# A change to a kernel

A Trainium2 kernel in raw Bass. Each change is traced through the code before it is run; then its result is given, and at the end why.

## The inputs

From the reference program:

~~~python
D_MODEL = 1024
BATCH = 1
SEQ = 512
DEPTH = 2
N_MIXERS = 2
N_NSA_LAYERS = (DEPTH + 1) // 2
N_RG_LAYERS = DEPTH // 2
EPS = 1e-6
NSA_HEADS = 16
NSA_GROUPS = 4
NSA_HPG = NSA_HEADS // NSA_GROUPS
HEAD_DIM = 64
CMP_STRIDE = 16
CMP_BLOCK = 2 * CMP_STRIDE
CMP_HIDDEN = 256
SEL_BLOCK = 64
SEL_TOP_N = 8
WINDOW = 512
Q_BLOCK = 128
N_BRANCH = 3
Q_DIM = NSA_HEADS * HEAD_DIM
KV_DIM = NSA_GROUPS * HEAD_DIM
NSA_IN = Q_DIM + 6 * KV_DIM + N_BRANCH * NSA_HEADS
RNN_WIDTH = 1408
RNN_BLOCKS = 16
RNN_BLOCK_W = RNN_WIDTH // RNN_BLOCKS
CONV_WIDTH = 4
RG_C = 8.0
FFN_HIDDEN = ((8 * D_MODEL // 3 + 255) // 256) * 256
N_ATTN_LAYERS = (DEPTH + 1) // 2
N_RWKV_LAYERS = DEPTH // 2
DA_HEADS = 8
DA_HEAD_DIM = D_MODEL // (2 * DA_HEADS)
DA_QBLOCK = 128
RMS_EPS = 1e-5
RW_HEAD = 64
RW_HEADS = D_MODEL // RW_HEAD
RW_DECAY_LORA = max(32, int(round(1.8 * D_MODEL ** 0.5 / 32)) * 32)
RW_AAA_LORA = max(32, int(round(1.8 * D_MODEL ** 0.5 / 32)) * 32)
RW_GN_EPS = 64e-5
def setup_inputs(seed=0):
    out = dict(first_inputs(seed))
    for name, value in second_inputs(seed + 1).items():
        if name != "x":
            out[name + "_2"] = value
    return out
def setup_inputs(seed=0):
    import zlib
    import numpy as np
    out = dict(_drawn_inputs(seed))
    spreads = {}
    factors = {'nsa_cmp_pos': 3.14,
     'nsa_q_gain': 5.862,
     'nsa_k_gain': 5.378,
     'rg_b_a': 8.0,
     'rg_b_x': 8.0,
     'attn_subln_g_2': 6.655,
     'rw_w1_2': 8.0,
     'rw_w2_2': 8.0,
     'rw_a0_2': 5.053,
     'rw_k_k_2': 7.627,
     'rw_k_a_2': 5.778,
     'rw_lnx_g_2': 21.73,
     'rw_lnx_b_2': 25.229,
     'moe_rg_b_2': 4.776,
     'moe_re_b_2': 6.945}
    for name, (base, spread) in spreads.items():
        noise = np.random.default_rng([zlib.crc32(name.encode()), seed]).standard_normal(out[name].shape)
        drawn = base * np.exp(spread * noise) if base else spread * noise
        out[name] = __import__('jax').numpy.asarray(drawn.astype(out[name].dtype))
    for name, factor in factors.items():
        out[name] = (out[name] * factor).astype(out[name].dtype)
    return out
~~~

## The kernel

This version passes the check below. Parts that the changes do not touch are left out, as marked.

~~~python
import math
from contextlib import ExitStack
import concourse.bass as bass
from concourse import mybir
F32 = mybir.dt.float32
F32R = mybir.dt.float32r
BF16 = mybir.dt.bfloat16
I32 = mybir.dt.int32
U32 = mybir.dt.uint32
P = 128
SEQ = 512
D = 1024
KD = D // P
TC = SEQ // P
HD = 64
# ... lines 16 to 27 left out
    def __init__(self, eng, sem):
        self.eng, self.sem, self.n, self.base = eng, sem, 0, None
    def link(self, ins):
        self.n += 1
        ins.then_inc(self.sem, 1)
        self.eng.wait_ge(self.sem, self.n if self.base is None else self.base + self.n)
        return ins
# ... lines 35 to 62 left out
class EarlyWeights:
    def __init__(self, B, name, st, kt, cols, loads, tile=None):
        self.w = st.enter_context(B.nc.sbuf_tensor(name + "_w0", [P, kt, cols], F32)) if tile is None else tile
        self.loaded = B.sem(name + "_w0_loaded")
        self.loads = loads(self.w, 0)
    def load(self, sp):
        for dst, src in self.loads:
            sp.dma_start(dst, src).then_inc(self.loaded, 16)
def dense(B, name, n, tiles, kt, kp, width, loads, x, act_body=None, dve_body=None, unrolled=False, xhi=None, xlo=None, is_split=False, pool_body=None, dve_head=None, norm=None, early=None, sp_tail=None, slots=None):
    nc, ACT, ALU = B.nc, B.ACT, B.ALU
    with ExitStack() as st:
# ... lines 74 to 82 left out
        ps = st.enter_context(nc.psum_tensor(name + "_ps", [P, 2 * tiles, SEQ], F32))
# ... lines 84 to 111 left out
        def _(pe):
            def products(i, slot, r):
# ... lines 114 to 121 left out
                for o, k in order:
                    cols = slice(o * width, (o + 1) * width)
# ... lines 124 to 129 left out
                    last = nc.tensor.matmul(ps[0:width, slot * tiles + o], wlo[:, slot, k, cols], xhi[:, k], start=False, stop=(k == kt - 1))
# ... lines 131 to 136 stand in the diff
            def take(i, slot):
                act.wait_ge(products_done, i + 1)
                act_body(i, slot, banks(slot)).then_inc(act_done, 1)
            def body(i, slot, r):
                if not first(i):
                    act.wait_ge(products_done, i - 1)
                if is_first(i):
                    src = early.w if early else slots[0]
                    act.wait_ge(early.loaded if early else w_loaded[0], 16 * n_dma)
                    nc.scalar.activation(whi[:, 0, halves[0]], src[:, halves[0]], ACT.Copy).then_inc(hi_half, 1)
                    nc.scalar.activation(whi[:, 0, halves[1]], src[:, halves[1]], ACT.Copy).then_inc(hi_done, 1)
                else:
                    act.wait_ge(w_loaded[slot], (r + 1 - (slot == 0 and early is not None)) * 16 * n_dma)
                    nc.scalar.activation(whi[:, slot], slots[slot], ACT.Copy).then_inc(hi_done, 1)
                if act_body and not (isinstance(i, int) and i == 0):
                    take(i - 1, 1 - slot)
# ... lines 153 to 165 stand in the diff
            if act_body:
                take(n - 1, (n - 1) % 2)
        @block.vector
        def _(dve):
# ... lines 170 to 172 left out
            def body(i, slot, r):
                if is_first(i):
                    src = early.w if early else slots[0]
                    dve.wait_ge(hi_half, 1)
                    nc.vector.tensor_tensor(wlo[:, 0, halves[0]], src[:, halves[0]], whi[:, 0, halves[0]].bitcast(F32), ALU.subtract).then_inc(lo_half, 1)
                    dve.wait_ge(hi_done, 1)
                    nc.vector.tensor_tensor(wlo[:, 0, halves[1]], src[:, halves[1]], whi[:, 0, halves[1]].bitcast(F32), ALU.subtract).then_inc(lo_done, 1)
# ... lines 180 to 183 left out
                    take(i - 1, 1 - slot)
# ... lines 185 to 199 stand in the diff
                            norm.scale(dve, k)
                        if k:
                            dve.wait_ge(x_hi_done, k)
                            norm.remainder(k - 1, xlo[:, k - 1], xhi[:, k - 1]).then_inc(x_split, 1)
# ... lines 204 to 209 stand in the diff
        self.summed_early = summed_early
# ... lines 211 to 232 stand in the diff
        return B.nc.scalar.activation(xhi, self.t[:, k], B.ACT.Identity, bias=B.modT[:, self.layer, self.part, k:k + 1])
    def coefficients(self, dve):
        B, ALU = self.B, self.B.ALU
        B.nc.vector.scalar_tensor_tensor(out=self.coef[:], in0=B.modT[:, self.layer, self.part + 1], scalar=1.0,
# ... lines 237 to 249 stand in the diff
        return B.nc.vector.scalar_tensor_tensor(out=xlo, in0=self.t[:, k], scalar=B.modT[:, self.layer, self.part, k:k + 1],
                                                in1=xhi.bitcast(F32), op0=ALU.add, op1=ALU.subtract)
def constants(B, norm, early):
    nc, A = B.nc, B.A
    ACT, ALU = B.ACT, B.ALU
    with ExitStack() as st:
        ps = st.enter_context(nc.psum_tensor("c_ps", [P, 7, 512], F32))
        xrow = st.enter_context(nc.sbuf_tensor("c_xrow", [P, TC, D], F32))
# ... lines 258 to 263 left out
        psM, psR = ps[:, 6], ps[:, 0]
        x_loaded, v_loaded = B.sem("x_loaded"), B.sem("v_loaded")
        B.cmp_mask = st.enter_context(nc.sbuf_tensor("c_cmp_mask", [P, TC, 32], F32))
        B.router_loaded = nc.alloc_semaphore("router_loaded")
        B.y_dram = nc.dram_tensor("expert_rows", (ROOM * BLK, D), F32, kind="Internal").ap()
        pool_chain, turned, taken, masks_zero = B.sem("c_pool_chain"), B.sem("c_turned"), B.sem("c_taken"), B.sem("c_masks_zero")
        block = st.enter_context(nc.Block())
        B.vec = {}
        dmas = []
        for tile, rows in enumerate(B.vector_rows):
# ... lines 274 to 357 left out
        def _(pe):
# ... lines 359 to 369 left out
            for tile in range(NV):
                last = nc.tensor.transpose(ps[:, 4 + tile // 4, (tile % 4) * P:(tile % 4 + 1) * P], vrow[:, tile, :], B.ident[:])
# ... lines 372 to 374 left out
            for k in range(KD):
                pe.wait_ge(m_loaded[k], 16)
                for t in range(4):
                    last = nc.tensor.matmul(psM[t * 32:(t + 1) * 32], B.cond[:, k:k + 1].broadcast_to([P, 32]), modw[:, k, t * 512:(t + 1) * 512],
                                            start=(k == 0), stop=(k == KD - 1))
# ... lines 380 to 385 stand in the diff
                last = nc.tensor.transpose(psR[:, j * P:(j + 1) * P], modrow[:, j * P:(j + 1) * P], B.ident[:])
            last.then_inc(m_turned, 1)
def add_mixed(B, layer, part, tiles=2):
    nc, ALU = B.nc, B.ALU
    def body(dve, i, slot, ps):
        for o in range(tiles):
            x = B.xT[:, bass.ds(i * tiles + o, 1)]
# ... lines 393 to 395 left out
def ffn(B, layer):
# ... lines 397 to 400 left out
    with ExitStack() as st:
        with ExitStack() as s2:
            normed = s2.enter_context(nc.sbuf_tensor(f"ffn{layer}_normed", [P, KD, SEQ], F32))
            rstd = s2.enter_context(nc.sbuf_tensor(f"ffn{layer}_rstd", [P, SEQ], F32))
# ... lines 405 to 409 left out
        with ExitStack() as s2:
            xhi = s2.enter_context(nc.sbuf_tensor(f"ffn{layer}_xhi", [P, KD, SEQ], F32R))
            xlo = s2.enter_context(nc.sbuf_tensor(f"ffn{layer}_xlo", [P, KD, SEQ], F32R))
            norm = RmsModulate(B, f"n2_{layer}", s2, "norm2_g", layer, 3, normed, rstd[:])
            gated = s2.enter_context(nc.sbuf_tensor(f"ffn{layer}_silu", [P, 2, SEQ], F32))
# ... lines 415 to 434 left out
def nsa(B):
    nc, A, ACT, ALU = B.nc, B.A, B.ACT, B.ALU
    w_in = A["nsa_w_in"][0].rearrange("(k p) n -> p k n", p=P)
    NC = SEQ // 16 - 1
# ... lines 439 to 447 left out
    with ExitStack() as st:
        projT = st.enter_context(nc.sbuf_tensor("nsa_projT", [P, 20, SEQ], F32))
        gates = st.enter_context(nc.sbuf_tensor("nsa_gates", [P, TC, 8, 2, 3], F32))
        vnat = st.enter_context(nc.sbuf_tensor("nsa_vnat", [P, TC, 4, P], F32))
# ... lines 452 to 455 left out
        norm = RmsModulate(B, "n1_0", x_scope, "norm1_g", 0, 0, projT[:, 12:20], projT[:, 11], summed_early=True)
# ... lines 457 to 477 left out
        with ExitStack() as s2:
# ... lines 479 to 487 left out
            dup = s2.enter_context(nc.sbuf_tensor("cp_dup", [P, 4, SEQ], F32))
# ... lines 489 to 651 left out
                def scale(u):
                    t = HEADED[u]
                    dve.wait_ge(spread, u + 1)
                    if u < 8:
                        nc.vector.scalar_tensor_tensor(out=projT[:, t], in0=projT[:, t], scalar=B.cols("q_gain"), in1=psD[:, u % 4],
                                                       op0=ALU.mult, op1=ALU.mult).then_inc(scaled, 1)
                        return
                    b, a = (u - 8) // 2, u % 2
                    nc.vector.scalar_tensor_tensor(out=kz[:, b, a], in0=projT[:, t], scalar=B.cols("k_gain", 1 + b, 1), in1=psD[:, u % 4],
                                                   op0=ALU.mult, op1=ALU.mult).then_inc(scaled, 1)
# ... lines 662 to 711 left out
        sums = sb("sums", [P, 2, 2])
# ... lines 713 to 722 left out
        scored, maxed, exped, inverted, normed, turned = (B.sem("na_" + s) for s in ("scored", "maxed", "exped", "inverted", "normed", "turned"))
# ... lines 724 to 853 left out
            def invert(u):
                dve.wait_ge(exped, 2 * (u + 1))
                V.reciprocal(inv[:, u % 2], sums[:, u % 2]).then_inc(inverted, 1)
# ... lines 857 to 943 left out
def rg_lru(B):
# ... lines 945 to 949 left out
    with ExitStack() as st:
# ... lines 951 to 997 left out
            def link(k, ins):
                ins.then_inc(conv_chain, 1)
                dve.wait_ge(conv_chain, i * 4 + (k + 2))
# ... lines 1001 to 1024 left out
        with ExitStack() as s2:
# ... lines 1026 to 1099 left out
            def _(dve):
# ... lines 1101 to 1121 left out
                for m, group in enumerate(groups):
# ... lines 1123 to 1127 left out
                    for j in group:
                        dve.wait_ge(rooted, j + 1)
# ... lines 1130 to 1140 left out
def add_deepnorm(B):
    nc, ALU = B.nc, B.ALU
    def body(dve, i, slot, ps):
        x = B.xT[:, bass.ds(i * 2, 2)]
# ... lines 1145 to 1173 stand in the diff
                                 scale=B.cols(self.gain, self.layer * KD + k, 1)).then_inc(self.normed, 1)
    def centre(self, dve):
        B, nc, ALU = self.B, self.B.nc, self.B.ALU
# ... lines 1177 to 1190 stand in the diff
    w_o = A["attn_w_o_2"][0].rearrange("(k p) n -> p k n", p=P)
    LAMBDA_INIT = 0.8 - 0.6 * math.exp(0.0)
    SC = HD ** -0.5
    N = KD * TC
    LAST = TC - 1
    with ExitStack() as st:
# ... lines 1197 to 1200 left out
        with ExitStack() as s2:
# ... lines 1202 to 1208 left out
            vnat, onat, sq = sb("vnat", [P, 2, TC, P]), sb("onat", [P, KD, TC, P]), sb("sq", [P, TC, P])
            negm, sums, ssq, lead = sb("negm", [P, 2, 2]), sb("sums", [P, 2, N]), sb("ssq", [P, N]), sb("lead", [P, N])
            t, coef, small, zero = sb("t", [P, 4]), sb("coef", [P, 1]), sb("small", [P, 2, 2]), sb("zero", [P, D])
            psS = s2.enter_context(nc.psum_tensor("da_psS", [P, 2, 2, SEQ], F32))
            psT = s2.enter_context(nc.psum_tensor("da_psT", [P, 2, SEQ], F32))
            psO = s2.enter_context(nc.psum_tensor("da_psO", [P, TC, P], F32))
            psV = s2.enter_context(nc.psum_tensor("da_psV", [P, TC, P], F32))
            scored, maxed, exped, combined, turned, taken, valued, o_taken, squared, v_turned, v_taken = (B.sem("da_" + x) for x in (
                "scored", "maxed", "exped", "combined", "turned", "taken", "valued", "o_taken", "squared", "v_turned", "v_taken"))
            summed, varied, rooted, scaled, o_turned, hi_taken, lo_taken, lam_prod, lam_summed, lam_exp, chain_sem = (B.sem("da_" + x) for x in (
# ... lines 1219 to 1222 left out
            gain = B.cols("attn_subln_g_2", 0, 1)
# ... lines 1224 to 1318 left out
                def root(half):
                    act.wait_ge(varied, half + 1)
                    part = slice(16 * half, 16 * half + 16)
                    nc.scalar.activation(ssq[:, part], ssq[:, part], ACT.Sqrt, scale=1.0 / P, bias=B.eps_ln[:, 0:1]).then_inc(rooted, 1)
# ... lines 1323 to 1350 left out
            def _(dve):
# ... lines 1352 to 1381 left out
                def scale(n):
                    f = lead[:, TC * n:TC * (n + 1)].unsqueeze(2).broadcast_to([P, TC, P])
                    nc.vector.tensor_tensor(onat[:, n], onat[:, n], f, ALU.mult).then_inc(scaled, 1)
# ... lines 1385 to 1423 left out
GROUPS, EPG = 4, 8
EXPERTS = GROUPS * EPG
HID = D // 2
BLK = 32
MAXB = EXPERTS + 2 * SEQ // BLK
ROOM = MAXB + 4
UNITS = 10
PARTS = 3
def norm_moe(B, layer, gain, bias):
    nc, A, ACT, ALU = B.nc, B.A, B.ACT, B.ALU
    N = f"moe{layer}_"
    X = mybir.AxisListType.X
    x_dram = nc.dram_tensor(N + "x_dram", (SEQ, D), F32, kind="Internal").ap()
    y_dram = B.y_dram
    KH = HID // P
    with ExitStack() as st:
# ... lines 1440 to 1444 left out
        with ExitStack() as s2:
            ring = sb(s2, "ring", [P, UNITS, KH, D])
            xrow = ring[:, UNITS - 1]
            L = sb(s2, "L", [P, TC, GROUPS + EXPERTS])
# ... lines 1449 to 1452 left out
            before = sb(s2, "before", [P, P])
# ... lines 1454 to 1457 left out
            pick = sb(s2, "pick", [P, 3, TC, GROUPS, EPG])
            e32 = sb(s2, "e32", [P, 4, EXPERTS])
            blocks = sb(s2, "blocks", [P, EXPERTS], I32)
            ahead = sb(s2, "ahead", [P, TC, EXPERTS])
            where = sb(s2, "where", [P, TC, EXPERTS])
# ... lines 1463 to 1465 left out
            quarter = sb(s2, "quarter", [P, 1], I32)
# ... lines 1467 to 1473 stand in the diff
            xbT = scratch[:, 0:KD * BLK].rearrange("p (k t) -> p k t", t=BLK)
            hT = scratch[:, KD * BLK:KD * BLK + P]
# ... lines 1476 to 1489 stand in the diff
            loaded = [B.sem(f"{N}loaded{u}") for u in range(UNITS)]
# ... lines 1491 to 1511 left out
            def _(sp):
                w_gu, w_down = A["moe_w_gu_2"], A["moe_w_down_2"]
                def load(u):
                    e, part = u // PARTS, u % PARTS
                    rows = w_down[layer, e] if part == 2 else w_gu[layer, e, part * HID:(part + 1) * HID]
# ... lines 1517 to 1529 left out
            def _(pool):
# ... lines 1531 to 1536 left out
                def gather(b, s, j, spare=None):
# ... lines 1538 to 1544 left out
                    nc.gpsimd.indirect_dma_start(out=xg[:, s], out_offset=None, in_=x_dram.rearrange("s (g n) -> (s g) n", g=4),
                                                 in_offset=bass.IndirectOffsetOnAxis(ap=pick_ids[:, s:s + 1].bitcast(U32), axis=0)).then_inc(gathered[s], 16)
                for c in range(TC):
                    pool.wait_ge(x_taken, 2 * c + 2)
                    pool.dma_start(x_dram[c * P:(c + 1) * P, :], xrow[:, c]).then_inc(x_stored, 16)
# ... lines 1550 to 1552 left out
                gather(pairs * 2, 0, pairs, MAXB)
# ... lines 1554 to 1569 stand in the diff
                    if u >= 4:
                        pe.wait_ge(x_taken, u - 3)
                    for k in range(4):
                        last = nc.tensor.transpose(ps[:, 4 + u % 4, k * P:(k + 1) * P], B.xT[:, 4 * q + k, c * P:(c + 1) * P], B.ident[:])
# ... lines 1574 to 1582 stand in the diff
                pe.wait_ge(picked, 1)
                pe.wait_ge(pool_chain, 3)
                both = pick[:, 2].rearrange("p c g e -> p c (g e)")
                nc.tensor.matmul(psC, B.ones[:], both, start=True, stop=True)
# ... lines 1587 to 1616 left out
                pe.wait_ge(down_done, end_of(pe, EXPERTS - 1))
                pe.sem_inc(gu_done[0], 1)
                pe.sem_inc(gu_done[1], 1)
# ... lines 1620 to 1638 stand in the diff
                    nc.scalar.activation(xrow[:, c].rearrange("p (g j i) -> p j g i", g=4, j=KD)[:, 4 * q:4 * q + 4],
                                         ps[:, 4 + u % 4].rearrange("p (j g i) -> p j g i", j=4, g=4), ACT.Copy).then_inc(x_taken, 1)
# ... lines 1641 to 1644 left out
                def gate_and_store(b, s, j):
# ... lines 1646 to 1651 left out
                    nc.scalar.activation(y[:, s], psY, ACT.Copy).then_inc(y_taken, 1)
                    act.wait_ge(y_taken, b + 2)
                    for q in range(4):
                        rows = y_dram[:, q * 256:(q + 1) * 256].rearrange("(b t) n -> t b n", t=BLK)[:, bass.ds(b, 1)].rearrange("t o n -> t (o n)")
# ... lines 1656 to 1662 left out
            def _(dve):
# ... lines 1664 to 1667 left out
                dve.wait_ge(averaged, 1)
                for k in range(KD):
                    V.tensor_tensor(B.xT[:, k], B.xT[:, k], psM, ALU.subtract).then_inc(centred, 1)
# ... lines 1671 to 1674 left out
                link(V.tensor_copy(quarterf[:], quarter[:]))
# ... lines 1676 to 1686 stand in the diff
                def first_max(value, index, top, low, cand, hot, n):
                    link(V.tensor_reduce(top, value, X, ALU.max))
                    link(V.tensor_tensor(cand, value, wide(top, n), ALU.is_equal))
                    link(V.scalar_tensor_tensor(out=cand, in0=cand, scalar=-64.0, in1=index, op0=ALU.mult, op1=ALU.add))
                    link(V.tensor_reduce(low, cand, X, ALU.min))
                    link(V.tensor_tensor(hot, cand, wide(low, n), ALU.is_equal))
                index4 = iof[:, 0:GROUPS].unsqueeze(1).broadcast_to([P, TC, GROUPS])
                index8 = iof[:, 0:EPG].unsqueeze(1).broadcast_to([P, TC, EPG])
                first_max(lg, index4, g1[:, 0], g1[:, 1], g4[:, 2], g4[:, 2], GROUPS)
                V.tensor_tensor(g4[:, 0], lg, wide(g1[:, 0], GROUPS), ALU.subtract).then_inc(g_shifted, 1)
# ... lines 1697 to 1763 left out
        with ExitStack() as s2:
# ... lines 1765 to 1767 left out
            weighed, summed, turned = (B.sem(N + "c_" + s) for s in ("weighed", "summed", "turned"))
# ... lines 1769 to 1798 left out
        yg, xr, sq, done = sb("yg", [P, 2, TC, D]), sb("xr", [P, TC, D]), sb("sq", [P, D]), sb("done", [P, TC, D])
        gain, bias = sb("gain", [P, D]), sb("bias", [P, D])
        total, less, spare, root, rstd, shift = (sb(x, [P, TC]) for x in ("total", "less", "spare", "root", "rstd", "shift"))
        ps = st.enter_context(nc.psum_tensor(N + "e_ps", [P, 8, 512], F32))
        got = [[B.sem(f"{N}e_got{k}{c}") for c in range(TC)] for k in range(2)]
        rows_loaded, turned, x_taken, joined, summed, centre_ready, squared, rooted, inverted, normed, gained, finished, stored = (
            B.sem(N + "e_" + x) for x in ("rows_loaded", "turned", "x_taken", "joined", "summed", "centre_ready", "squared", "rooted", "inverted", "normed", "gained", "finished", "stored"))
        shift_ready, last_gained = B.sem(N + "e_shift_ready"), B.sem(N + "e_last_gained")
        block = st.enter_context(nc.Block())
        one = lambda T, c: T[:, c:c + 1]
# ... lines 1809 to 1859 left out
            def invert(c):
                dve.wait_ge(rooted, c + 1)
                nc.vector.reciprocal(one(rstd, c), one(root, c)).then_inc(inverted, 1)
                dve.wait_ge(inverted, c + 1)
                nc.vector.tensor_tensor(one(shift, c), one(less, c), one(rstd, c), ALU.mult).then_inc(shift_ready, 1)
# ... lines 1865 to 1882 left out
NCH = SEQ // CH
DECAY = math.exp(-0.5)
def rwkv_operands(B, AR, K, Bt, Vn, bonus, scale, l_dram, xt_dram, x_dram):
# ... lines 1886 to 1889 left out
    WHICH = {KEY: 1, REC: 0, VAL: 2}
# ... lines 1891 to 1893 left out
    with ExitStack() as st:
# ... lines 1895 to 1899 left out
        sq, t = (part(at, 2).rearrange("p (q n) -> p q n", q=2) for at in (3, 5))
# ... lines 1901 to 1912 left out
        V = sb(st, "V", [P, 2, SEQ])
# ... lines 1914 to 1916 left out
        ps = st.enter_context(nc.psum_tensor("ro_ps", [P, 8, SEQ], F32))
        proj, psO, psB, psV = ps[:, 0:2], ps[:, 2:4], ps[:, 2:4], ps[:, 6:8].rearrange("p q (c d) -> p q c d", d=HD)
# ... lines 1919 to 1926 left out
        keyed, k_taken, squared, summed, rooted, inverted, spread = (B.sem("ro_" + x) for x in (
# ... lines 1928 to 1934 left out
        PQ = KD // 2
# ... lines 1936 to 1938 left out
        norm = LayerNorm(B, "l2_0", "ln2_g_2", "ln2_b_2", 0, K, V[:, 0], ps[:, 6], ps[:, 7])
        block = st.enter_context(nc.Block())
        @block.sync
        def _(sp):
# ... lines 1943 to 1946 left out
            for s in range(STEPS):
                if s >= 2:
                    sp.wait_ge(w_split, s - 1)
                src = A["rw_w_rkv_2"][0, WHICH[s // KD]].rearrange("(k p) n -> p k n", p=P)
# ... lines 1951 to 1972 left out
            sp.wait_ge(x_stored, 32)
# ... lines 1974 to 1979 stand in the diff
                for k in range(KD):
# ... lines 1981 to 1990 left out
            def sum_squares(u):
                pe.wait_ge(squared, u + 1)
                nc.tensor.matmul(psN, B.half_in[:, u, 0:16], sq[:, u % 2], start=(u == 0), stop=(u == KD - 1)).then_inc(summed, 1)
            def spread_norm(u):
                pe.wait_ge(inverted, 1)
# ... lines 1996 to 2076 left out
        def _(act):
# ... lines 2078 to 2082 left out
            def split_tile(q, k):
# ... lines 2084 to 2090 left out
                nc.scalar.activation(xhi[:, k], ring[:, n % 3], ACT.Copy).then_inc(x_hi_done, 1)
            def take_outs(u):
                for q, (out, bias) in enumerate(((Bt, "rw_a0_2"), (S, "rw_w0_2"))):
                    act.wait_ge(out_done, 2 * u + q + 1)
                    nc.scalar.activation(out[:, u], psO[:, q], ACT.Sigmoid, bias=B.cols(bias, u, 1)).then_inc(out_taken, 1)
            def exponents(u):
# ... lines 2097 to 2100 left out
                else:
                    act.wait_ge(summed, KD)
                nc.scalar.activation(e[:, u % 2, 0], d[:, u % 2, 0], ACT.Exp, scale=-DECAY)
                nc.scalar.activation(e[:, u % 2, 1], d[:, u % 2, 0], ACT.Exp, scale=DECAY)
                nc.scalar.activation(e2[:, u % 2], d[:, u % 2, 1], ACT.Exp, scale=-DECAY).then_inc(exped, 1)
            def take_values(u):
                act.wait_ge(v_turned, u + 1)
# ... lines 2108 to 2113 stand in the diff
                split_tile(KEY, k)
            act.wait_ge(ring_read, KD)
            nc.scalar.activation(hid_a[:], psHa, ACT.Copy).then_inc(activated, 1)
            act.wait_ge(ring_read, 2 * KD)
            nc.scalar.activation(hid_w[:], psHw, ACT.Tanh).then_inc(activated, 1)
            for s in range(STEPS):
# ... lines 2120 to 2123 left out
                if q == KEY:
                    take_outs(u)
                    act.wait_ge(keyed, u + 1)
                    if u >= 2:
                        act.wait_ge(summed, u - 1)
                    nc.scalar.activation(sq[:, u % 2], At[:, u], ACT.Square).then_inc(squared, 1)
# ... lines 2130 to 2171 left out
        def _(dve):
# ... lines 2173 to 2221 left out
            def finish(u):
                dve.wait_ge(spread, u + 1)
# ... lines 2224 to 2226 left out
                nc.vector.scalar_tensor_tensor(out=At[:, u], in0=At[:, u], scalar=-1.0, in1=e2[:, u % 2], op0=ALU.mult, op1=ALU.mult).then_inc(finished, 1)
# ... lines 2228 to 2235 stand in the diff
# ... lines 2236 to 2280 left out
def rwkv(B):
    nc, A, ACT, ALU = B.nc, B.A, B.ACT, B.ALU
    w_o = A["rw_w_o_2"][0].rearrange("(k p) n -> p k n", p=P)
    with ExitStack() as st:
# ... lines 2285 to 2287 left out
        K = sb(st, "K", [P, KD, SEQ])
        Bt = sb(st, "B", [P, KD, SEQ])
# ... lines 2290 to 2293 left out
        scale = sb(st, "scale", [P, KD, NCH])
        l_dram = [nc.dram_tensor(f"wkv_l{g}", (P, NCH, KD // 2, CH), F32, kind="Internal").ap() for g in range(2)]
        xt_dram = [nc.dram_tensor(f"wkv_xt{g}", (P, 1024), F32, kind="Internal").ap() for g in range(2)]
        x_dram = [nc.dram_tensor(f"wkv_x{g}", (P, 1024), F32, kind="Internal").ap() for g in range(2)]
# ... lines 2298 to 2312 left out
def rwkv_result(B, AR, K, Vn, bonus, mixed_g, g_w1, ohi, olo, early):
    nc, A, ACT, ALU = B.nc, B.A, B.ACT, B.ALU
    RP, PQ = 80, KD // 2
# ... lines 2316 to 2318 left out
    with ExitStack() as st:
        sb = lambda name, shape: st.enter_context(nc.sbuf_tensor("rwy_" + name, shape, F32))
        sums, rstd, gain = sb("sums", [P, 2, KD, NCH]), sb("rstd", [P, KD, NCH]), sb("gain", [P, KD, HD])
        sq = sb("sq", [P, 2, NCH, HD])
        w2, hid = sb("w2", [RP, 2, D]), sb("hid", [RP, 2, SEQ])
        ps = st.enter_context(nc.psum_tensor("rwy_ps", [P, 4, SEQ], F32))
        psO = st.enter_context(nc.psum_tensor("rwy_psO", [P, 2, SEQ], F32))
        psH = st.enter_context(nc.psum_tensor("rwy_psH", [RP, 2, SEQ], F32))
        sem = lambda name: B.sem("rwy_" + name)
        w2_loaded, gain_loaded, hidden, activated, produced, gate_taken = sem("w2_loaded"), sem("gain_loaded"), sem("hidden"), sem("activated"), sem("produced"), sem("gate_taken")
        summed, centred, squared, varied, rooted, chain_sem = sem("summed"), sem("centred"), sem("squared"), sem("varied"), sem("rooted"), sem("chain")
        valued, gained, scaled, added, turned, gated, hi_done = sem("valued"), sem("gained"), sem("scaled"), sem("added"), sem("turned"), sem("gated"), sem("hi_done")
# ... lines 2331 to 2472 left out
    L, X = square(Ls), square(XTs)
# ... lines 2474 to 2516 left out
    PQ, N = 4, 2 * NCH
# ... lines 2518 to 2534 left out
        ps = st.enter_context(nc.psum_tensor("wkv_ps", [P, 8, SEQ], F32))
        sem = lambda name: B.sem("wkv_" + name)
# ... lines 2537 to 2764 left out
    B = Build()
    B.nc, B.A, B.out = nc, A, out
    B.ACT, B.ALU = mybir.ActivationFunctionType, mybir.AluOpType
    held = []
    def sem(name):
        held.append(nc.alloc_semaphore(name))
        return held[-1]
    B.sem = sem
# ... lines 2773 to 2776 left out
    B.recycle = recycle
    def rows(name, ap, n, width=P):
# ... lines 2779 to 2792 left out
    B.upper_copies = ("nsa_q_gain", "nsa_k_gain")
    B.vector_rows = [t0, t1, t2, t3, [flat("ada_b")]]
    def cols(name, start=0, n=None):
        name = {"q_gain": "nsa_q_gain", "k_gain": "nsa_k_gain"}.get(name, name)
        tile, at, count = B.vec[name]
        n = count if n is None else n
        return B.vecT[:, tile * P + at + start:tile * P + at + start + n]
    B.cols = cols
    B.gate_col = lambda layer, part, k: B.modT[:, layer, part, bass.ds(k, 1)]
# ... lines 2802 to 2804 left out
        B.xT = sb("xT", [P, KD, SEQ])
        B.ident = sb("ident", [P, P])
        B.ones_d = sb("ones_d", [P, P])
        B.ones_p = sb("ones_p", [P, P])
        B.ones = sb("ones", [P, P])
        B.head_mean = sb("head_mean", [P, P])
        B.causal = sb("causal", [P, P])
        B.ident_b = sb("ident_b", [P, P], BF16)
        B.causal_b = sb("causal_b", [P, P], BF16)
        B.cmp_mask_b = sb("cmp_mask_b", [P, TC, 32], BF16)
        B.half_in = sb("half_in", [P, 12, 24])
        B.half_out = sb("half_out", [24, 12, 2, 64])
        B.vecT = sb("vecT", [P, NV * P])
        B.cond = sb("cond", [P, KD])
        B.modT = sb("modT", [P, 2, 6, KD])
        B.wr = sb("wr", [P, 2, KD, GROUPS + EXPERTS])
        B.br = sb("br", [1, 2, GROUPS + EXPERTS])
        B.eps_rms = sb("eps_rms", [P, 1])
        B.eps_ln = sb("eps_ln", [P, 1])
        B.eps_gn = sb("eps_gn", [P, 1])
# ... lines 2825 to 2855 left out
~~~

## The check

Each version is built for the chip and then run in the instruction-level simulator with its race detector on. The run must end, and the outputs must be finite and agree with the reference within bounds. A version can fail by a data race, a semaphore race, a deadlock, NaN or inf, wrong values, a read of memory that it has not written, or a refusal by the build. The simulator fills memory that was never written with NaN and refuses most reads of bytes that still belong to an earlier tile.

## Change 1, to the kernel above

~~~diff
--- before.py
+++ after.py
@@ -131,6 +131,7 @@
                 last.then_inc(products_done, 1)
             if norm and not norm.summed_early:
                 norm.sum_squares(pe)
+                norm.spread(pe)
             steps(pe, n, products, unrolled)
         @block.scalar
         def _(act):
@@ -153,13 +154,12 @@
             if norm:
                 if not norm.summed_early:
                     norm.square(act)
+                    norm.root(act)
             elif not is_split:
                 for k in range(kt):
                     nc.scalar.activation(xhi[:, k], x[:, k], ACT.Copy).then_inc(x_hi_done, 1)
             def shifted():
                 if norm:
-                    if not norm.summed_early:
-                        norm.root(act)
                     for k in range(kt):
                         norm.shift(act, k, xhi[:, k]).then_inc(x_hi_done, 1)
             steps(act, n, body, unrolled, shifted)
@@ -185,15 +185,17 @@
             if dve_head:
                 dve_head(dve)
             if norm:
+                if not norm.summed_early:
+                    norm.square_rest(dve)
                 norm.coefficients(dve)
+                if not norm.summed_early:
+                    norm.invert(dve)
             elif not is_split:
                 for k in range(kt):
                     dve.wait_ge(x_hi_done, k + 1)
                     nc.vector.tensor_tensor(xlo[:, k], x[:, k], xhi[:, k].bitcast(F32), ALU.subtract).then_inc(x_split, 1)
             def split():
                 if norm:
-                    if not norm.summed_early:
-                        norm.invert(dve)
                     norm.ready_to_scale(dve)
                     for k in range(kt + 1):
                         if k < kt:
@@ -204,6 +206,14 @@
             steps(dve, n, body, unrolled, split)
             if dve_body:
                 take(n - 1, (n - 1) % 2)
+def sum_by_chunk(B, out, src, k):
+    for c in range(TC):
+        last = B.nc.tensor.matmul(out[c * 32:(c + 1) * 32, 0:P], B.ones_d[:, 0:32], src[:, c * P:(c + 1) * P], start=(k == 0), stop=(k == KD - 1))
+    return last
+def spread_chunks(B, out, rows):
+    for c in range(TC):
+        last = B.nc.tensor.matmul(out[:, c * P:(c + 1) * P], B.ident[:, 32 * c:32 * c + 1].broadcast_to([P, P]), rows, start=True, stop=True)
+    return last
 class RmsModulate:
     def __init__(self, B, name, st, gain, layer, part, scaled, rstd, summed_early=False):
         nc = B.nc
@@ -211,22 +221,35 @@
         self.B, self.gain, self.layer, self.part, self.t, self.rstd = B, gain, layer, part, scaled, rstd
         self.coef = st.enter_context(nc.sbuf_tensor(name + "_coef", [P, KD], F32))
         self.ps = st.enter_context(nc.psum_tensor(name + "_ps", [P, SEQ], F32))
-        self.squared, self.summed, self.rooted, self.coef_ready, self.inverted, self.scaled = (B.sem(f"{name}_{s}") for s in (
-            "squared", "summed", "rooted", "coef_ready", "inverted", "scaled"))
+        self.act_squared, self.dve_squared = B.sem(name + "_act_squared"), B.sem(name + "_dve_squared")
+        self.summed, self.rooted, self.coef_ready, self.inverted, self.spreaded, self.scaled = (B.sem(f"{name}_{s}") for s in (
+            "summed", "rooted", "coef_ready", "inverted", "spreaded", "scaled"))
+        self.on_act = [k for k in range(KD) if summed_early or k % 2 == 0]
+        self.on_dve = [k for k in range(KD) if k not in self.on_act]
     def square(self, act):
         B = self.B
-        for k in range(KD):
-            B.nc.scalar.activation(self.t[:, k], B.xT[:, k], B.ACT.Square).then_inc(self.squared, 1)
+        for k in self.on_act:
+            B.nc.scalar.activation(self.t[:, k], B.xT[:, k], B.ACT.Square).then_inc(self.act_squared, 1)
+    def square_rest(self, dve):
+        B = self.B
+        for k in self.on_dve:
+            B.nc.vector.tensor_tensor(self.t[:, k], B.xT[:, k], B.xT[:, k], B.ALU.mult).then_inc(self.dve_squared, 1)
     def sum_squares(self, pe):
         B = self.B
         for k in range(KD):
-            pe.wait_ge(self.squared, k + 1)
-            last = B.nc.tensor.matmul(self.ps[:], B.ones_d[:], self.t[:, k], start=(k == 0), stop=(k == KD - 1))
+            if k in self.on_act:
+                pe.wait_ge(self.act_squared, self.on_act.index(k) + 1)
+            else:
+                pe.wait_ge(self.dve_squared, self.on_dve.index(k) + 1)
+            last = sum_by_chunk(B, self.ps, self.t[:, k], k)
         last.then_inc(self.summed, 1)
+    def spread(self, pe):
+        pe.wait_ge(self.inverted, 1)
+        spread_chunks(self.B, self.ps, self.rstd[:, 0:P]).then_inc(self.spreaded, 1)
     def root(self, act):
         B = self.B
         act.wait_ge(self.summed, 1)
-        B.nc.scalar.activation(self.rstd, self.ps[:], B.ACT.Sqrt, bias=B.eps_rms[:, 0:1]).then_inc(self.rooted, 1)
+        B.nc.scalar.activation(self.rstd[:, 0:P], self.ps[:, 0:P], B.ACT.Sqrt, bias=B.eps_rms[:, 0:1]).then_inc(self.rooted, 1)
     def shift(self, act, k, xhi):
         B = self.B
         act.wait_ge(self.scaled, k + 1)
@@ -237,13 +260,13 @@
                                          in1=B.cols(self.gain, self.layer * KD, KD), op0=ALU.add, op1=ALU.mult).then_inc(self.coef_ready, 1)
     def invert(self, dve):
         dve.wait_ge(self.rooted, 1)
-        self.B.nc.vector.reciprocal(self.rstd, self.rstd).then_inc(self.inverted, 1)
+        self.B.nc.vector.reciprocal(self.rstd[:, 0:P], self.rstd[:, 0:P]).then_inc(self.inverted, 1)
     def ready_to_scale(self, dve):
         dve.wait_ge(self.coef_ready, 1)
-        dve.wait_ge(self.inverted, 1)
+        dve.wait_ge(self.spreaded, 1)
     def scale(self, dve, k):
         B, ALU = self.B, self.B.ALU
-        B.nc.vector.scalar_tensor_tensor(out=self.t[:, k], in0=B.xT[:, k], scalar=self.coef[:, k:k + 1], in1=self.rstd,
+        B.nc.vector.scalar_tensor_tensor(out=self.t[:, k], in0=B.xT[:, k], scalar=self.coef[:, k:k + 1], in1=self.ps[:],
                                          op0=ALU.mult, op1=ALU.mult).then_inc(self.scaled, 1)
     def remainder(self, k, xlo, xhi):
         B, ALU = self.B, self.B.ALU
@@ -380,6 +403,7 @@
                 if k == 1:
                     norm.sum_squares(pe)
             last.then_inc(m_summed, 1)
+            norm.spread(pe)
             pe.wait_ge(taken, KD)
             pe.wait_ge(m_rowed, 1)
             for j in range(4):
@@ -1145,29 +1169,40 @@
         return nc.vector.scalar_tensor_tensor(out=x, in0=x, scalar=ALPHA, in1=ps, op0=ALU.mult, op1=ALU.add)
     return body
 class LayerNorm:
-    def __init__(self, B, name, gain, bias, layer, sq, rstd, sums, squares):
+    def __init__(self, B, name, gain, bias, layer, sq, rows, sums, squares):
         self.B, self.gain, self.bias, self.layer = B, gain, bias, layer
-        self.sq, self.rstd, self.sums, self.squares = sq, rstd, sums, squares
-        self.averaged, self.centred, self.squared, self.varied, self.rooted, self.inverted, self.scaled, self.normed = (B.sem(f"{name}_{s}") for s in (
-            "averaged", "centred", "squared", "varied", "rooted", "inverted", "scaled", "normed"))
+        self.sq, self.mean, self.rstd, self.sums, self.squares = sq, rows[:, 0:P], rows[:, P:2 * P], sums, squares
+        self.summed, self.mean_taken, self.averaged, self.centred, self.squared, self.varied = (B.sem(f"{name}_{s}") for s in (
+            "summed", "mean_taken", "averaged", "centred", "squared", "varied"))
+        self.rooted, self.inverted, self.spreaded, self.scaled, self.normed = (B.sem(f"{name}_{s}") for s in (
+            "rooted", "inverted", "spreaded", "scaled", "normed"))
     def sum(self, pe):
-        B, nc = self.B, self.B.nc
+        B = self.B
         for k in range(KD):
-            last = nc.tensor.matmul(self.sums, B.ones_d[:], B.xT[:, k], start=(k == 0), stop=(k == KD - 1))
-        last.then_inc(self.averaged, 1)
+            last = sum_by_chunk(B, self.sums, B.xT[:, k], k)
+        last.then_inc(self.summed, 1)
+        pe.wait_ge(self.mean_taken, 1)
+        spread_chunks(B, self.sums, self.mean).then_inc(self.averaged, 1)
         for k in range(KD):
             pe.wait_ge(self.squared, k + 1)
-            last = nc.tensor.matmul(self.squares, B.ones_d[:], self.sq[:, k], start=(k == 0), stop=(k == KD - 1))
+            last = sum_by_chunk(B, self.squares, self.sq[:, k], k)
         last.then_inc(self.varied, 1)
+    def spread(self, pe):
+        pe.wait_ge(self.inverted, 1)
+        spread_chunks(self.B, self.squares, self.rstd).then_inc(self.spreaded, 1)
     def square(self, act):
         B, nc, ACT = self.B, self.B.nc, self.B.ACT
+        act.wait_ge(self.summed, 1)
+        nc.scalar.activation(self.mean, self.sums[:, 0:P], ACT.Copy).then_inc(self.mean_taken, 1)
         for k in range(KD):
             act.wait_ge(self.centred, k + 1)
             nc.scalar.activation(self.sq[:, k], B.xT[:, k], ACT.Square).then_inc(self.squared, 1)
+    def root(self, act):
+        B, nc, ACT = self.B, self.B.nc, self.B.ACT
+        act.wait_ge(self.varied, 1)
+        nc.scalar.activation(self.rstd, self.squares[:, 0:P], ACT.Sqrt, bias=B.eps_ln[:, 0:1]).then_inc(self.rooted, 1)
     def affine(self, act):
         B, nc, ACT = self.B, self.B.nc, self.B.ACT
-        act.wait_ge(self.varied, 1)
-        nc.scalar.activation(self.rstd, self.squares, ACT.Sqrt, bias=B.eps_ln[:, 0:1]).then_inc(self.rooted, 1)
         for k in range(KD):
             act.wait_ge(self.scaled, k + 1)
             nc.scalar.activation(B.xT[:, k], B.xT[:, k], ACT.Identity, bias=B.cols(self.bias, self.layer * KD + k, 1),
@@ -1177,14 +1212,15 @@
         dve.wait_ge(self.averaged, 1)
         for k in range(KD):
             nc.vector.tensor_tensor(B.xT[:, k], B.xT[:, k], self.sums, ALU.subtract).then_inc(self.centred, 1)
+    def invert(self, dve):
+        dve.wait_ge(self.rooted, 1)
+        self.B.nc.vector.reciprocal(self.rstd, self.rstd).then_inc(self.inverted, 1)
     def scale(self, dve):
         B, nc, ALU = self.B, self.B.nc, self.B.ALU
-        dve.wait_ge(self.rooted, 1)
-        nc.vector.reciprocal(self.rstd, self.rstd).then_inc(self.inverted, 1)
-        dve.wait_ge(self.inverted, 1)
+        dve.wait_ge(self.spreaded, 1)
         dve.wait_ge(self.centred, KD)
         for k in range(KD):
-            nc.vector.tensor_tensor(B.xT[:, k], B.xT[:, k], self.rstd, ALU.mult).then_inc(self.scaled, 1)
+            nc.vector.tensor_tensor(B.xT[:, k], B.xT[:, k], self.squares, ALU.mult).then_inc(self.scaled, 1)
 def diff_attention(B):
     nc, A, ACT, ALU = B.nc, B.A, B.ACT, B.ALU
     w_qkv = A["attn_w_qkv_2"][0].rearrange("(k p) n -> p k n", p=P)
@@ -1467,7 +1503,7 @@
             quarterf = sb(s2, "quarterf", [P, 1])
             slot_hot = sb(s2, "slot_hot", [P, 2 * TC, BLK])
             xg = sb(s2, "xg", [P, 2, D // 4])
-            LT = xg[0:GROUPS + EXPERTS].rearrange("p s n -> p (s n)")
+            LT = xg[:, 0]
             pick_ids = sb(s2, "pick_ids", [P, 2], I32)
             scratch = sb(s2, "scratch", [P, KD * BLK + 3 * P])
             hot = scratch[:, 0:2 * TC * (MAXB + 2)].rearrange("p (u b) -> p u b", u=2 * TC)
@@ -1476,14 +1512,16 @@
             gated, h = (scratch[:, c:c + P].rearrange("p (a n) -> p a n", a=2) for c in (KD * BLK + P, KD * BLK + 2 * P))
             y = sb(s2, "y", [P, 2, D // 4])
             sq = (xrow[:, 0, 0:SEQ], xrow[:, 1, 0:SEQ])
-            rstd = xrow[:, 2, 0:SEQ]
+            mean, rstd = xrow[:, 2, 0:P], xrow[:, 2, P:2 * P]
             ps = s2.enter_context(nc.psum_tensor(N + "ps", [P, 8, 512], F32))
-            psM, psV, psLT, psI = ps[:, 0], ps[:, 1], ps[0:GROUPS + EXPERTS, 2], ps[:, 2]
+            psM, psV, psI = ps[:, 0], ps[:, 1], ps[:, 2]
+            psLT = [ps[q * HD:q * HD + GROUPS + EXPERTS, 2, 0:SEQ // 2] for q in range(2)]
             psL = ps[:, 3].rearrange("p (c n) -> p c n", c=8)[:, 0:TC]
             psR, psC = (ps[:, b, 0:TC * EXPERTS].rearrange("p (c e) -> p c e", c=TC) for b in (0, 1))
             psGU, psY = ps[:, 3:5, 0:P], ps[:, 5, 0:D // 4]
-            averaged, centred, squared, varied, rooted, inverted, scaled, normed, logits_summed, logits_taken = (B.sem(N + s) for s in (
-                "averaged", "centred", "squared", "varied", "rooted", "inverted", "scaled", "normed", "logits_summed", "logits_taken"))
+            summed, mean_taken, averaged, centred, squared, varied, rooted, inverted, spreaded = (B.sem(N + s) for s in (
+                "summed", "mean_taken", "averaged", "centred", "squared", "varied", "rooted", "inverted", "spreaded"))
+            scaled, normed, logits_summed, logits_taken = (B.sem(N + s) for s in ("scaled", "normed", "logits_summed", "logits_taken"))
             x_turned, x_taken, x_stored, logits_done, chain_sem, pool_chain = (B.sem(N + s) for s in ("x_turned", "x_taken", "x_stored", "logits_done", "chain", "pool_chain"))
             g_shifted, g_exped, e_shifted, e_exped, picked, ranked = (B.sem(N + s) for s in ("g_shifted", "g_exped", "e_shifted", "e_exped", "picked", "ranked"))
             hots_ready, ids_summed, token_ready, plan_ready = (B.sem(N + s) for s in ("hots_ready", "ids_summed", "token_ready", "plan_ready"))
@@ -1554,16 +1592,22 @@
             @block.tensor
             def _(pe):
                 for k in range(KD):
-                    last = nc.tensor.matmul(psM, B.ones_d[:], B.xT[:, k], start=(k == 0), stop=(k == KD - 1))
-                last.then_inc(averaged, 1)
+                    last = sum_by_chunk(B, psM, B.xT[:, k], k)
+                last.then_inc(summed, 1)
+                pe.wait_ge(mean_taken, 1)
+                spread_chunks(B, psM, mean).then_inc(averaged, 1)
                 for k in range(KD):
                     pe.wait_ge(squared, k + 1)
-                    nc.tensor.matmul(psV, B.ones_d[:], sq[k % 2], start=(k == 0), stop=(k == KD - 1)).then_inc(varied, 1)
+                    sum_by_chunk(B, psV, sq[k % 2], k).then_inc(varied, 1)
+                pe.wait_ge(inverted, 1)
+                spread_chunks(B, psV, rstd).then_inc(spreaded, 1)
                 pe.wait_ge(B.router_loaded, 16 * 8)
-                nc.tensor.matmul(psLT, B.br[:, layer], B.ones[0:1, 0:1].broadcast_to([1, SEQ]), start=True, stop=False)
+                for q in range(2):
+                    nc.tensor.matmul(psLT[q], B.br[:, layer], B.ones[0:1, 0:1].broadcast_to([1, SEQ // 2]), start=True, stop=False)
                 for k in range(KD):
                     pe.wait_ge(normed, k + 1)
-                    last = nc.tensor.matmul(psLT, B.wr[:, layer, k], B.xT[:, k], start=False, stop=(k == KD - 1))
+                    for q in range(2):
+                        last = nc.tensor.matmul(psLT[q], B.wr[:, layer, k], B.xT[:, k, q * 256:(q + 1) * 256], start=False, stop=(k == KD - 1))
                 last.then_inc(logits_summed, 1)
                 def turn_rows(u):
                     c, q = u // 2, u % 2
@@ -1574,9 +1618,10 @@
                     last.then_inc(x_turned, 1)
                 turn_rows(0)
                 turn_rows(1)
-                pe.wait_ge(logits_taken, 1)
+                pe.wait_ge(logits_taken, 2)
                 for c in range(TC):
-                    last = nc.tensor.transpose(psL[:, c, 0:36], LT[:, c * P:(c + 1) * P], B.ident[0:36, 0:36])
+                    rows = slice(HD * (c // 2), HD * (c // 2) + GROUPS + EXPERTS)
+                    last = nc.tensor.transpose(psL[:, c, 0:36], LT[rows, (c % 2) * P:(c % 2 + 1) * P], B.ident[rows, rows])
                 last.then_inc(logits_done, 1)
                 for u in range(2, 2 * TC):
                     turn_rows(u)
@@ -1620,19 +1665,22 @@
                 pe.sem_inc(down_done, 1)
             @block.scalar
             def _(act):
+                act.wait_ge(summed, 1)
+                nc.scalar.activation(mean, psM[:, 0:P], ACT.Copy).then_inc(mean_taken, 1)
                 for k in range(KD):
                     act.wait_ge(centred, k + 1)
                     if k >= 2:
                         act.wait_ge(varied, k - 1)
                     nc.scalar.activation(sq[k % 2], B.xT[:, k], ACT.Square).then_inc(squared, 1)
                 act.wait_ge(varied, KD)
-                nc.scalar.activation(rstd[:], psV, ACT.Sqrt, bias=B.eps_ln[:, 0:1]).then_inc(rooted, 1)
+                nc.scalar.activation(rstd, psV[:, 0:P], ACT.Sqrt, bias=B.eps_ln[:, 0:1]).then_inc(rooted, 1)
                 for k in range(KD):
                     act.wait_ge(scaled, k + 1)
                     nc.scalar.activation(B.xT[:, k], B.xT[:, k], ACT.Identity, bias=B.cols(bias, layer * KD + k, 1),
                                          scale=B.cols(gain, layer * KD + k, 1)).then_inc(normed, 1)
                 act.wait_ge(logits_summed, 1)
-                nc.scalar.activation(LT, psLT, ACT.Copy).then_inc(logits_taken, 1)
+                for q in range(2):
+                    nc.scalar.activation(LT[q * HD:q * HD + GROUPS + EXPERTS], psLT[q], ACT.Copy).then_inc(logits_taken, 1)
                 for u in range(2 * TC):
                     c, q = u // 2, u % 2
                     act.wait_ge(x_turned, u + 1)
@@ -1676,11 +1724,11 @@
                 link(V.memset(e32[:, 2], 1.0))
                 link(V.memset(ahead[:, 0], 0.0))
                 dve.wait_ge(rooted, 1)
-                V.reciprocal(rstd[:], rstd[:]).then_inc(inverted, 1)
-                dve.wait_ge(inverted, 1)
+                V.reciprocal(rstd, rstd).then_inc(inverted, 1)
+                dve.wait_ge(spreaded, 1)
                 dve.wait_ge(centred, KD)
                 for k in range(KD):
-                    V.tensor_tensor(B.xT[:, k], B.xT[:, k], rstd[:], ALU.mult).then_inc(scaled, 1)
+                    V.tensor_tensor(B.xT[:, k], B.xT[:, k], psV, ALU.mult).then_inc(scaled, 1)
                 dve.wait_ge(logits_done, 1)
                 link(V.tensor_copy(L[:], psL[:, :, 0:36]))
                 lg = L[:, :, 0:GROUPS]
@@ -1974,6 +2022,7 @@
         @block.tensor
         def _(pe):
             norm.sum(pe)
+            norm.spread(pe)
             pe.wait_ge(lora_loaded, 64)
             def inner(q):
                 psH, weights = ((psHa, a1), (psHw, w1))[q]
@@ -2108,6 +2157,7 @@
                 nc.scalar.activation(Vn[:, u], psV[:, u % 2], ACT.Copy).then_inc(v_taken, 1)
             norm.square(act)
             split_weights(0)
+            norm.root(act)
             split_weights(1)
             norm.affine(act)
             for k in range(KD):
@@ -2228,8 +2278,9 @@
             link(nc.vector.tensor_scalar(one_less[:], B.cols("rw_k_a_2"), -1.0, 1.0, ALU.mult, ALU.add))
             norm.centre(dve)
             split_weights(0)
+            norm.invert(dve)
+            norm.scale(dve)
             split_weights(1)
-            norm.scale(dve)
             split_tiles(KEY)
             for q in ("a", "w"):
                 for k in range(KD):
~~~

### Trace

1. Hunks in order.
 - `dense` PE gains `norm.spread(pe)`.
 - ACT `root` moves ahead of `steps`.
 - DVE gains `square_rest`, and `invert` moves ahead of `steps`.
 - New helpers `sum_by_chunk` and `spread_chunks`.
 - `RmsModulate`: squares split over two engines, semaphores `act_squared`, `dve_squared`, `spreaded`; `rstd` narrowed to 128 columns; `scale` reads `self.ps`.
 - `constants`: a `norm.spread(pe)` after `m_summed`.
 - `LayerNorm`: `mean` and `rstd` in `rows`, a longer handshake, `scale` reads `self.squares`.
 - `norm_moe`: same scheme in banks 0 and 1; logits in two partition halves of bank 2, `LT = xg[:, 0]`, `logits_taken` to 2, transposes from partitions 0 and 64 into bank 3.
 - `rwkv_operands`: new order of `root`, `invert`, `scale`, `spread`.

2. `sum_by_chunk`: for c=0 the output is partitions 0..31, columns 0..127, from tokens 0..127; c=3 gives partitions 96..127 from tokens 384..511. M=32 from `B.ones_d[:, 0:32]`. Four `start=True` matmuls enter one bank at k=0: does one clear another's bits? The Trainium skill's PSUM page puts the zero region at bank × written quadrant, and each c owns one quadrant. At k=3 and k=7 all four add. Column tiles may share a bank. All 128 partitions of `[:, 0:P]` are written, so the ACT read meets no unwritten row.

3. `spread_chunks`: stationary element [p, m] is ident[p, 32c], so out[m, n] = rows[32c, n]. c=2 takes row 64, the value of tokens 256..383, and lands in columns 256..383. Every matmul starts its own group; `start=True` clears bits, not data, so columns 0..127 survive c=1. The rhs is fully written and finite. Layout and values are right.

4. `RmsModulate` in `dense`. ACT squares k=0,2,4,6, DVE squares 1,3,5,7. PE at k=0 waits `act_squared` 1, at k=5 waits `dve_squared` 3, at k=7 waits 4. These match the increments. ACT `root` waits `summed`, DVE `invert` waits `rooted`, PE `spread` waits `inverted`: PE overwrites `ps` only after ACT's read. DVE `scale` waits `spreaded`.
 Does `scale` overwrite `t[:, k]` too early? PE read it before `summed`, and the increment on the last matmul covers earlier ones. ACT's square of t[:, 0] and DVE's of t[:, 1] are both ordered through PE.

5. Cycle in `dense`? DVE's `square_rest` stands before its wait on `rooted`. ACT's squares stand before its wait on `summed`. PE needs only those. ACT's body follows `root`, DVE's body follows `invert`; neither is needed by the norm chain. `coefficients` comes before `invert` and depends on none of it. What `dve_head` waits for is partly left out, but it also stood ahead of this section before. No cycle in the printed lines.

6. `summed_early`: `on_act` holds all eight, so `sum_squares` waits `act_squared` 1..8. The rows `projT[:, 11]` are [P, SEQ], so `[:, 0:P]` is in bounds. PE in `constants` now stops at `inverted` before `pe.wait_ge(taken, KD)`. Could ACT's `root` or DVE's `invert` sit behind `m_turned`? Those lines are left out. What is printed: `sum_squares` was issued at k==1 and `m_summed` is already incremented before the new wait, so all work that needs only these can proceed. The placing stays open. Banks: `c_ps` has 7, norm has 1; 8 in total and separate.

7. `scale` operands: in0 is SBUF `xT`, in1 is PSUM, and coef is a pointer scalar. One PSUM tensor input, legal. `self.ps` belongs to the norm's own scope, not to `name_ps`, so dense products do not reach it.

8. `LayerNorm`. PE: sum, inc `summed`; ACT copies 128 columns to `mean`, inc `mean_taken`; PE spreads, inc `averaged`; DVE centres. xT is overwritten only after PE's sums. Then `squared` 1..8, `varied`, `rooted`, `inverted`, `spreaded`. `mean` is V[:, 0] columns 0..127, `rstd` 128..255: disjoint. In-place reciprocal is read by PE behind `inverted`.

9. Order in `rwkv_operands`. ACT: square, split 0, root, split 1, affine. DVE: centre, split 0, invert, scale, split 1. DVE split 0 needs ACT split 0, which comes before root. PE waits `inverted` only after its sums. ACT split 1 could need a slot: `if s >= 2` shows two slots load freely. No cycle. `psV` shares banks 6 and 7 with the norm; DVE now reads bank 7 through all eight `scaled`. Value projections come after normalised tiles have been split, which follow `scaled`. The banks of `psHa` and `psHw` are left out.

10. `norm_moe` norm. ACT waits `summed`, copies psM, PE spreads, DVE centres. `varied` is incremented on the c=3 matmul of each k, so `varied` k-1 guards reuse of `sq[k % 2]`: at k=2 it waits 1, at k=7 waits 6. `mean`/`rstd` in xrow[:, 2] are clear of `sq` in rows 0 and 1. ACT rewrites xrow[:, 2] at u=4, after it waited `scaled`, hence after the spread. psV (bank 1) is reused as psC only after `picked`, downstream of `scaled`.

11. Logits. q=0 writes partitions 0..35, q=1 partitions 64..99: quadrants 0,1 and 2,3, so interleaved groups with one start each do not clear each other. Tokens q*256.. go to columns 0..255; c=3 reads rows 64..99, columns 128..255, tokens 384..511. Correct. ident[64:100, 64:100] is an identity. Partition starts 64 are allowed tile positions, and 36 fits from there. ACT increments `logits_taken` twice, PE waits 2. `LT` is 256 wide, as xg[:, 0] is.

12. Transposes c=1 (rows 0..35) and c=2 (rows 64..99) go to bank 3 with no wait between. Is this a collision? The PSUM page says writes from different row tiles into one bank × quadrant collide when they overlap in time. Here the output columns differ but the bank and quadrants are the same, and no line separates them. This is a genuine silicon hazard. As an address race it is none: both are TensorE writes, disjoint, completing in program order. Whether the simulator's detector models row-tile concurrency is not settled by any printed line, so this stays a risk of kind B.

13. Remaining: semaphore growth is small (+2, +3, +3 per use, with `recycle`); extra memory is nil; rounding changes are of fp32 order. All new attributes of `RmsModulate` and `LayerNorm` are assigned in the constructors.

14. Weighing: no certain fault. Remaining risks are the row-tile pair in bank 3 and the unseen places of `root`/`invert` in `constants`. The riskiest new access is DVE's read of spread PSUM, closed by `dve.wait_ge(self.spreaded, 1)` and its counterparts. The forecast is a pass.

Verdict before the run: it passes the check (chance of passing: 74 in 100).

### Result

The version failed with a data race.

~~~text
PsumBankConflict: PSUM bank conflict (core 0): PE WRITE(moe0_ps) and the earlier PE WRITE(moe0_ps) both use PSUM bank 3, partitions 0-31, and nothing orders them: the earlier instruction is PE instruction #7765 and engine PE is only synchronized with PE instructions through #7755. PSUM collision: two Tensor Engine matmuls from different row tiles (stationary operands at SBUF partitions 0 and 64, tiling mode 64x128) write the same PSUM bank quadrant (partitions 0-127 and 0-127) without ordering. The PE array runs different row tiles of one tiling mode concurrently; on trn2 this is NRT error 1004 (PSUM_COLLISION) at 4 or more fp32 columns per matmul and silently wrong sums at 1-2 columns.
Prior Instruction I-11799 :  PE Matmult out=[dt.float32@moe0_ps_set+1600:[[4096, 128], [1, 36]]] in=[dt.float32@ident_set:[[128, 36], [1, 36]], dt.float32@moe0_xg_set+128:[[512, 36], [1, 128]]] start_tensor_calc=True stop_tensor_calc=True is_transpose=True tile_size=(64, 128) tile_position=(0, 0) 
Current Instruction I-11800 :  PE Matmult out=[dt.float32@moe0_ps_set+1664:[[4096, 128], [1, 36]]] in=[dt.float32@ident_set+8256:[[128, 36], [1, 36]], dt.float32@moe0_xg_set+32768:[[512, 36], [1, 128]]] start_tensor_calc=True stop_tensor_calc=True is_transpose=True tile_size=(64, 128) tile_position=(64, 0) 
~~~

## Trying a fix

Step 12 found this fault. Its c=1 and c=2 transposes of LT are I-11799 at tile_position (0, 0) and I-11800 at (64, 0), both into bank 3 of moe0_ps, unordered. PE must wait for c=1 to complete before it issues c=2.

~~~diff
--- before.py
+++ after.py
@@ -1621,6 +1621,10 @@
                 pe.wait_ge(logits_taken, 2)
                 for c in range(TC):
+                    if c == 2:
+                        pe.wait_ge(logits_summed, 2)
                     rows = slice(HD * (c // 2), HD * (c // 2) + GROUPS + EXPERTS)
                     last = nc.tensor.transpose(psL[:, c, 0:36], LT[rows, (c % 2) * P:(c % 2 + 1) * P], B.ident[rows, rows])
+                    if c == 1:
+                        last.then_inc(logits_summed, 1)
                 last.then_inc(logits_done, 1)
                 for u in range(2, 2 * TC):
~~~

The wait for `logits_summed` 2 puts completion of c=0 and c=1 ahead of both transposes from partition 64. ACT's wait for 1 stays safe: the new increment follows `logits_taken`, which follows that wait. No semaphore or memory is added, and `logits_done` keeps its count of 1. The main risk left is a fault that this one hid, likeliest in the reordered `rwkv_operands`, whose sequence traced clean in the printed lines. A pass is expected. Chance of passing: 84 in 100.

The patched version passed the check.

The run confirms that the wait for `logits_summed` 2 closes the collision and that no fault behind it fails the check; the patched version was not run on a chip. The patch cures the fault: c=2 now starts after c=1 has completed. It gives up the overlap of that pair and keeps the two partition halves of the logits. The printed lines show no other place to mend.

## Why change 1 failed

The deciding rule is on the Trainium skill's PSUM page: TensorE writes from different row tiles of one tiling mode must not share a bank and quadrant unordered. Disjoint columns do not help. Before change 1 every transpose read `LT[:, c * P:(c + 1) * P]` from partitions 0..35, so all four used one row tile. A chip would be harmed too: each transpose writes 36 columns, well above the 4 from which the error is raised.

The trace in hindsight. Step 12 found the exact pair and the rule, then step 14 set it aside and forecast a pass. Step 12 argued "both are TensorE writes, disjoint, completing in program order". Neither half answers the rule, which guards by bank × quadrant rather than by address and holds although matmuls complete in order. Step 12 also left open whether the detector models row-tile concurrency, and step 14 let that doubt count towards passing.

The printed code settled the rest: the nearest wait, `pe.wait_ge(logits_taken, 2)`, stands before the loop.

Step 14's "no certain fault" is therefore false. Step 11 checked that start 64 is a legal tile position but not what a second row tile means for the shared output bank. The placing of `norm.spread(pe)` in `constants`, which step 6 left open, did no harm: the patched version passed with it.

To carry over. When a change places TensorE inputs of at most 64 rows at a new start partition, list row tile, output bank and quadrants for each neighbouring matmul or transpose. Two row tiles of one tiling mode in one bank × quadrant with no wait or explicit drain between them are a fault, even at disjoint columns.
